# A change to a kernel

A Trainium2 kernel in Tile. Each change is traced through the code before it is run; then its result is given, and at the end why.

## The inputs

From the reference program:

~~~python
D_MODEL = 1024
BATCH = 1
SEQ = 256
DEPTH = 1
HEAD_DIM = 64
SWA_HEADS = 4
SWA_KV_HEADS = 2
SWA_WINDOW = 128
SWA_BLOCK = 128
MOBA_HEADS = 4
MOBA_BLOCK = 256
MOBA_TOPK = 3
MOBA_QCHUNK = 64
DN_HEADS = 4
DN_HEAD_DIM = 128
DN_CONV = 4
DN_CHUNK = 64
D_FF = 2816
FFN_CONV = 3
NORM_EPS = 1e-6
NEG_INF = -1e30
SWA_Q = SWA_HEADS * HEAD_DIM
SWA_KV = SWA_KV_HEADS * HEAD_DIM
MOBA_W = MOBA_HEADS * HEAD_DIM
DN_W = DN_HEADS * DN_HEAD_DIM
MIX_WIDTH = SWA_Q + MOBA_W + DN_W
IN_SPLIT_SIZES = (SWA_Q, SWA_KV, SWA_KV, MOBA_W, MOBA_W, MOBA_W, 3 * DN_W, DN_W, DN_HEADS, DN_HEADS)
IN_WIDTH = SWA_Q + 2 * SWA_KV + 3 * MOBA_W + 4 * DN_W + 2 * DN_HEADS
kernel_name = 'hybrid_swa_moba_gdn_block'
_drawn_inputs = setup_inputs
def setup_inputs(seed: int = 0) -> dict:
    key = jax.random.key(seed)
    ks = jax.random.split(key, 16)
    f32 = jnp.float32
    def nrm(k, shape, scale):
        return jax.random.normal(k, shape, f32) * scale
    dt = jnp.exp(jax.random.uniform(ks[6], (DEPTH, DN_HEADS), f32)
                 * (math.log(0.1) - math.log(0.001)) + math.log(0.001))
    return {
        'x': nrm(ks[0], (BATCH, SEQ, D_MODEL), 1.0),
        'mix_pre_norm': 1.0 + nrm(ks[1], (DEPTH, D_MODEL), 0.05),
        'w_in': nrm(ks[2], (DEPTH, D_MODEL, IN_WIDTH), D_MODEL ** -0.5),
        'swa_sinks': nrm(ks[3], (DEPTH, SWA_HEADS), 0.5),
        'dn_conv_w': nrm(ks[4], (DEPTH, DN_CONV, 3 * DN_W), DN_CONV ** -0.5),
        'dn_a_log': jnp.log(jax.random.uniform(ks[5], (DEPTH, DN_HEADS), f32, 1.0, 16.0)),
        'dn_dt_bias': dt + jnp.log(-jnp.expm1(-dt)),
        'dn_norm': 1.0 + nrm(ks[7], (DEPTH, DN_HEAD_DIM), 0.05),
        'w_out': nrm(ks[8], (DEPTH, MIX_WIDTH, D_MODEL), MIX_WIDTH ** -0.5),
        'mix_post_norm': 1.0 + nrm(ks[9], (DEPTH, D_MODEL), 0.05),
        'ffn_pre_norm': 1.0 + nrm(ks[10], (DEPTH, D_MODEL), 0.05),
        'w_up': nrm(ks[11], (DEPTH, D_MODEL, 2 * D_FF), D_MODEL ** -0.5),
        'ffn_conv_w': nrm(ks[12], (DEPTH, FFN_CONV, 2 * D_FF), FFN_CONV ** -0.5),
        'ffn_conv_b': nrm(ks[13], (DEPTH, 2 * D_FF), 0.02),
        'w_down': nrm(ks[14], (DEPTH, D_FF, D_MODEL), D_FF ** -0.5),
        'ffn_post_norm': 1.0 + nrm(ks[15], (DEPTH, D_MODEL), 0.05),
    }
def setup_inputs(seed=0):
    import zlib
    import numpy as np
    out = dict(_drawn_inputs(seed))
    spreads = {}
    factors = {'ffn_conv_b': 3.456}
    for name, (base, spread) in spreads.items():
        noise = np.random.default_rng([zlib.crc32(name.encode()), seed]).standard_normal(out[name].shape)
        drawn = base * np.exp(spread * noise) if base else spread * noise
        out[name] = __import__('jax').numpy.asarray(drawn.astype(out[name].dtype))
    for name, factor in factors.items():
        out[name] = (out[name] * factor).astype(out[name].dtype)
    return out
~~~

## The kernel

This version passes the check below. Parts that the changes do not touch are left out, as marked.

~~~python
from contextlib import ExitStack
import concourse.bass as bass
import concourse.tile as tile
from concourse import mybir
from concourse._compat import with_exitstack
F32 = mybir.dt.float32
F32R = mybir.dt.float32r
I32 = mybir.dt.int32
AF = mybir.ActivationFunctionType
ALU = mybir.AluOpType
AX = mybir.AxisListType
P = 128
S = 256
NT = S // P
D = 1024
KT = D // P
H = 4
FF = 2816
NP = FF // P
EPS = 1e-6
BIG = 1e30
N_GDN = 12
N_ATT = 7
W_BVA = 392
PRM = 48 + 44 * 4 + 1
C_ID, C_U, C_MC, C_LV = 0, 128, 256, 384
C_AB = C_LV + 6 * 32
C_SL = C_AB + 512
C_W = C_SL + 4
HL = 6
CH_M = 1024
NEWT = 0
PLAN = """
g0 x g1 g2 G g3 n d0 a0 a1 d1 k g4 i a2 g5 p0 g6 g7 I2 A1 v1 I3 g8 g9 I4 g10 I5 j A0 g11 v0 J r0 r1 q z0 c z1 X C o0 o1 a3 a4 a5 t1 a6 t0 p1 v2 t2 t3 v3
"""
CH_F = 256
FL = 6
TM = 3
BORD = "00 01 02 10 11 12 20 21 22 30 31 32"
WARM = 12
CH_B = W_BVA
WO = "40 41 50 51 60 00 10 20 30 70 u u 610 710 010 110 210 310 | 611 711 011 111 | 211 311"
LATE = 5
SP = [0, 0, 4, 4]
@with_exitstack
def hybrid_block(ctx: ExitStack, tc, a):
    nc = tc.nc
    V, A, G, T = nc.vector, nc.scalar, nc.gpsimd, nc.tensor
    cp = ctx.enter_context(tc.tile_pool(name="cp", bufs=1))
    wp = ctx.enter_context(tc.tile_pool(name="wp", bufs=3))
    ps = ctx.enter_context(tc.tile_pool(name="ps", bufs=4, space=bass.MemoryType.PSUM))
    def mm(name):
        return ps.tile([P, 512], F32, tag="mm", name=name)
    def sm(name):
        return ps.tile([P, 512], F32, tag="sm", name=name)
    def v4(t):
        return t.rearrange("p (h c) -> p h c", h=H)
    def hs(t, h):
        return t[:, h * P:(h + 1) * P]
    def newton(pool, w, n, name):
        r = pool.tile([P, n], F32, tag=f"nr{n}", name=f"{name}_r")
        V.tensor_scalar(r.bitcast(I32), w.bitcast(I32), -0.5, 1597463007.0 - 2.0 ** 22 - 2.0 ** 31, ALU.mult, ALU.add)
        t = pool.tile([P, n], F32, tag=f"nt{n}", name=f"{name}_t")
        for _ in range(3):
            if NEWT == 0:
                V.tensor_tensor(t, r, r, ALU.mult)
                V.tensor_tensor(t, t, w, ALU.mult)
                V.scalar_tensor_tensor(r, t, 1.5, r, ALU.subtract, ALU.mult)
            elif NEWT == 1:
                G.tensor_tensor(t, r, r, ALU.mult)
                G.tensor_tensor(t, t, w, ALU.mult)
                V.scalar_tensor_tensor(r, t, 1.5, r, ALU.subtract, ALU.mult)
            else:
                G.tensor_tensor(t, r, r, ALU.mult)
                G.tensor_tensor(t, t, w, ALU.mult)
                G.tensor_scalar(t, t, 1.5, None, ALU.subtract)
                G.tensor_tensor(r, t, r, ALU.mult)
        return r
    def rms_scale(pool, parts, name, meanwhile=None):
        w0 = pool.tile([P, 1], F32, tag="nw0", name=f"{name}_w0")
        V.tensor_scalar(w0, parts[0], -0.5 / D, -0.5 * EPS, ALU.mult, ALU.add)
        w = pool.tile([P, 1], F32, tag="nw", name=f"{name}_w")
        V.scalar_tensor_tensor(w, parts[1], -0.5 / D, w0, ALU.mult, ALU.add)
        s = pool.tile([P, 1], F32, tag="ns", name=f"{name}_s")
        A.activation(s, w, AF.Sqrt, scale=-2.0)
        if meanwhile:
            meanwhile()
        r = pool.tile([P, 1], F32, tag="nr", name=f"{name}_r")
        V.reciprocal(r, s)
        t = pool.tile([P, 1], F32, tag="nt", name=f"{name}_t")
        V.tensor_scalar(t, r, r, w, ALU.mult, ALU.mult)
        V.scalar_tensor_tensor(r, t, 1.5, r, ALU.add, ALU.mult)
        return r
    def warm(pool, func, src, name):
        t = pool.tile([P, 1], F32, name=name)
        A.activation(t, src, func, scale=0.0)
    def two(pool, tag, name):
        return [pool.tile([P, 1], F32, tag=f"{tag}{j}", name=f"{name}{j}") for j in range(2)]
    def load(src, name):
        w = src.shape[1] * (src.shape[2] if len(src.shape) == 3 else 1)
        raw = wp.tile([P, 2048], F32, tag="raw", name=f"{name}_raw")
        nc.sync.dma_start(raw[:, :w], src)
        return raw
    def split(raw, c, step, name, chunk=1024, pool=None, tag="", bufs=None):
        pool, bufs = pool or wp, bufs or HL
        hi = pool.tile([P, 1024], F32R, tag=f"{tag}hi", bufs=bufs, name=f"{name}_hi{c}")
        lo = pool.tile([P, 1024], F32R, tag=f"{tag}lo", bufs=bufs, name=f"{name}_lo{c}")
        for b in range(0, step, chunk):
            e = min(b + chunk, step)
            A.copy(hi[:, b:e], raw[:, c + b:c + e])
            V.tensor_tensor(lo[:, b:e], raw[:, c + b:c + e], hi[:, b:e].bitcast(F32), ALU.subtract)
        return hi, lo
    def load_split(src, w, name, *rest, raw=None):
        raw = load(src, name) if raw is None else raw
        step = w // 2 if w > 1024 else w
        return [split(raw, c, step, name, *rest) for c in range(0, w, step)]
    def split_evac(hi, lo, src, scale=None):
        if scale is None:
            return A.copy(hi, src), V.tensor_tensor(lo, src, hi.bitcast(F32), ALU.subtract)
        return (A.activation(hi, src, AF.Copy, scale=scale),
                V.scalar_tensor_tensor(lo, src, scale, hi.bitcast(F32), ALU.mult, ALU.subtract))
    cst = cp.tile([P, C_W], F32, name="cst")
    prm = cp.tile([P, PRM], F32, name="prm")
    row = cp.tile([P, 12], F32, name="row")
    xt = [cp.tile([P, D], F32, name=f"xt{n}") for n in range(NT)]
    zero = cp.tile([P, 1], F32, name="zero")
    G.memset(zero, 0.0)
    bias = cst[:, C_AB:C_AB + 512].rearrange("p (g c) -> p g c", g=2)
    qsc = cst[:, C_SL:C_SL + 4]
    ident = cst[:, C_ID:C_ID + P]
    umat = cst[:, C_U:C_U + P]
    cw = prm[:, 0:48].rearrange("p (c w) -> p c w", w=4)
    fw = prm[:, 48:48 + 176].rearrange("p (c w) -> p c w", w=4)
    dnn = prm[:, PRM - 1:PRM]
    sinks, alog, dtb = row[:, 0:4], row[:, 4:8], row[:, 8:12]
    hT_hi = cp.tile([P, KT, S], F32R, name="hT_hi")
    hT_lo = cp.tile([P, KT, S], F32R, name="hT_lo")
    mT_hi = cp.tile([P, KT, S], F32R, name="mT_hi")
    mT_lo = cp.tile([P, KT, S], F32R, name="mT_lo")
    def norm_transpose(src, r, w, xn, n, name):
        pts = []
        for j in range(2):
            c = slice(j * 512, (j + 1) * 512)
            V.scalar_tensor_tensor(xn[:, c], src[:, c], r, w[j], ALU.mult, ALU.mult)
            pts.append(sm(f"{name}_p{n}{j}"))
            for q in range(4):
                T.transpose(hs(pts[j], q), xn[:, (4 * j + q) * P:(4 * j + q + 1) * P], ident)
        return pts
    def h_evac(pts, n, j):
        ks, ts = slice(4 * j, 4 * j + 4), slice(n * P, (n + 1) * P)
        pt = v4(pts[j])
        A.copy(hT_hi[:, ks, ts], pt)
        V.tensor_tensor(hT_lo[:, ks, ts], pt, hT_hi[:, ks, ts].bitcast(F32), ALU.subtract)
    def passes(hi, lo, hhi, hlo):
        return ((hi, hhi), (hi, hlo), (lo, hhi))
    def proj_cm(pt, w):
        hi, lo = w
        i = 0
        for k in range(KT):
            for x, h in passes(hi, lo, hT_hi, hT_lo):
                T.matmul(pt[:, :S], x[:, k * P:(k + 1) * P], h[:, k, :], start=(i == 0), stop=(i == 3 * KT - 1))
                i += 1
    def proj_tm(pt, ws, n, wd):
        i = 0
        for k in range(KT):
            (hi, lo), c = ws[k // 2], k % 2 * wd
            for x, h in passes(hi, lo, hT_hi, hT_lo):
                T.matmul(pt[:, :wd], h[:, k, n * P:(n + 1) * P], x[:, c:c + wd],
                         start=(i == 0), stop=(i == 3 * KT - 1))
                i += 1
    with ExitStack() as mctx:
        mp = mctx.enter_context(tc.tile_pool(name="mp", bufs=1))
        kp = mctx.enter_context(tc.tile_pool(name="kp", bufs=2))
        pre = mp.tile([P, KT], F32, name="pre")
        nc.scalar.dma_start(pre, a["pre"])
        ones = mp.tile([P, P], F32, name="ones")
        G.memset(ones, 1.0)
        fx = [mp.tile([P, 2 * (S + W_BVA)], F32, tag=t, name=f"fx{k}") for k, t in enumerate(("R", "gb", "DL", "L"))]
        for k in range(KT // 2):
            nc.sync.dma_start(fx[k], a["fx"][:, k, :])
        early = {"wg0": load(a["wg"][:, 0:2].rearrange("p t c -> p (t c)"), "wg0")}
        nc.sync.dma_start(cst[:, 0:P], a["cst"][:, 0:P])
        nc.sync.dma_start(prm, a["prm"])
        nc.sync.dma_start(row, a["row"].to_broadcast([P, 12]))
        nc.sync.dma_start(cst[:, P:], a["cst"][:, P:])
        def weights(src, c, total, per, store, name):
            if c == len(store):
                k = min(per, total - c)
                store.extend(load_split(src[:, c:c + k].rearrange("p t c -> p (t c)"), k * src.shape[2], name, CH_M,
                                        raw=early.pop(name, None)))
        R = mp.tile([P, NT, H, P], F32, tag="R", name="R")
        kT = mp.tile([P, H, S], F32, name="kT")
        qT = mp.tile([P, H, S], F32, name="qT")
        vT = mp.tile([P, H, S], F32, tag="vz", name="vT")
        Ef = mp.tile([P, 8, P], F32, name="Ef")
        gb = mp.tile([P, NT, H, P], F32, tag="gb", name="gb")
        DL = mp.tile([P, NT, H, P], F32, tag="DL", name="DL")
        L = mp.tile([P, NT * H, P], F32, tag="L", name="L")
        kd = mp.tile([P, H, P], F32, name="kd")
        kb = mp.tile([P, H, P], F32, name="kb")
        va = mp.tile([P, NT, 384], F32, name="va")
        ba = mp.tile([P, NT, 8], F32, name="ba")
        wz, wg, wa = [], [], []
        rx = mp.tile([P, NT], F32, name="rx")
        rh = mp.tile([P, NT], F32, name="rh")
        rbc = mp.tile([P, S], F32, name="rbc")
        pt = [mm(f"pb{n}") for n in range(NT)]
        with tc.manual_schedule(engines={V.engine, A.engine, T.engine}):
            warm(cp, AF.Sqrt, zero, "warm_s")
            idle = mm("idle")
            for i in range(WARM):
                T.matmul(hs(idle, i % 4), ones, ones, start=True, stop=True)
            w, sq = [], []
            for j in range(KT // 2):
                xs = fx[j][:, 0:2 * S]
                sq.append(kp.tile([P, 2 * S], F32, tag="jk", name=f"n1_sq{j}"))
                G.tensor_tensor(sq[j], xs, xs, ALU.mult)
                if 0 < j < KT // 2 - 1:
                    G.tensor_tensor(sq[j], sq[j - 1], sq[j], ALU.add)
                for k in (2 * j, 2 * j + 1):
                    x = xs[:, k % 2 * S:(k % 2 + 1) * S]
                    A.activation(hT_hi[:, k, :], x, AF.Copy, scale=pre[:, k:k + 1])
                    V.scalar_tensor_tensor(hT_lo[:, k, :], x, pre[:, k:k + 1], hT_hi[:, k, :].bitcast(F32),
                                           ALU.mult, ALU.subtract)
                w.append(split(fx[j], 2 * S, 2 * W_BVA, f"wb{j}", CH_B))
            V.tensor_tensor(sq[-1], sq[-2], sq[-1], ALU.add)
            order = BORD.split()
            for s in order:
                k, i = 2 * int(s[0]), int(s[1])
                x, h = passes(*w[k // 2], hT_hi, hT_lo)[i]
                for b in range(2):
                    for n in range(NT):
                        T.matmul(pt[n][:, :W_BVA], h[:, k + b, n * P:(n + 1) * P], x[:, b * W_BVA:(b + 1) * W_BVA],
                                 start=(s == order[0] and b == 0), stop=(s == order[-1] and b == 1))
            ss = sm("p_ss")
            for j in range(2):
                T.matmul(ss[:, :S], ones, sq[-1][:, j * S:(j + 1) * S], start=(j == 0), stop=(j == 1))
            rw = kp.tile([P, S], F32, tag="cv", name="rw")
            V.tensor_scalar(rw, ss[:, :S], -0.5 / D, -0.5 * EPS, ALU.mult, ALU.add)
            rs = kp.tile([P, S], F32, tag="th", name="rs")
            A.activation(rs, rw, AF.Sqrt, scale=-2.0)
            V.reciprocal(rbc, rs)
            V.tensor_tensor(rs, rbc, rbc, ALU.mult)
            V.tensor_tensor(rs, rs, rw, ALU.mult)
            V.scalar_tensor_tensor(rbc, rs, 1.5, rbc, ALU.add, ALU.mult)
        def token_rows():
            pr = sm("p_r")
            for n in range(NT):
                T.transpose(hs(pr, n), rbc[:, n * P:(n + 1) * P], ident)
            V.tensor_copy(rx, pr[:, :NT * P].rearrange("p (n c) -> p n c", n=NT)[:, :, 0])
            G.tensor_scalar(rh, rx, 0.5, None, ALU.mult)
            for n in range(NT):
                V.tensor_scalar(ba[:, n, :], pt[n][:, 384:392], rx[:, n:n + 1], None, ALU.mult)
                A.activation(va[:, n, :], pt[n][:, :384], AF.Copy, scale=rx[:, n:n + 1])
        def x_rows():
            for n in range(NT):
                nc.sync.dma_start(xt[n], a["x"][n * P:(n + 1) * P, :])
        def gdn(c):
            weights(a["wg"], c, N_GDN, 2, wg, f"wg{c}")
            pt = mm(f"pg{c}")
            proj_cm(pt, wg[c])
            m = kp.tile([P, S], F32, tag="cm", name=f"cm{c}")
            V.tensor_tensor(m, pt[:, :S], rbc, ALU.mult)
            t = kp.tile([P, S], F32, tag="cv", name=f"cv{c}")
            A.activation(t, m, AF.Copy, scale=cw[:, c, 3:4])
            for s in range(1, 4):
                V.scalar_tensor_tensor(t[:, s:], m[:, :S - s], cw[:, c, 3 - s:4 - s], t[:, s:],
                                       ALU.mult, ALU.add)
            th = kp.tile([P, S], F32, tag="th", name=f"th{c}")
            A.activation(th, t, AF.Tanh, scale=0.5)
            V.scalar_tensor_tensor((kT, qT, vT)[c // 4][:, c % 4, :], th, 1.0, t, ALU.add, ALU.mult)
        aT = mp.tile([P, N_ATT, S], F32, name="aT")
        def att(c):
            weights(a["wa"], c, N_ATT, 2, wa, f"wa{c}")
            pt = mm(f"pa{c}")
            proj_cm(pt, wa[c])
            if c in (0, 1, 3, 4):
                i = c if c < 2 else c - 1
                V.scalar_tensor_tensor(aT[:, c, :], pt[:, :S], qsc[:, i:i + 1], rbc, ALU.mult, ALU.mult)
            else:
                V.tensor_tensor(aT[:, c, :], pt[:, :S], rbc, ALU.mult)
        ident_r = mp.tile([P, P], F32R, name="ident_r")
        mask_r = mp.tile([P, P], F32R, name="mask_r")
        dn5 = mp.tile([P, 1], F32, name="dn5")
        nsk = mp.tile([P, H], F32, name="nsk")
        def gt(name, pool=kp):
            return pool.tile([P, NT, H], F32, name=name)
        beta, g = gt("g_beta", mp), gt("g_g", mp)
        gc = mp.tile([P, 2, NT, H], F32, name="gc")
        kd_e = mp.tile([P, H], F32, name="kd_e")
        eg1 = mp.tile([P, H], F32, name="eg1")
        def gates():
            G.tensor_copy(ident_r, ident)
            G.tensor_copy(mask_r, cst[:, C_MC:C_MC + P])
            y, th, ab, ex = gt("g_y"), gt("g_th"), gt("g_ab"), gt("g_ex")
            G.tensor_tensor(y, ba[:, :, 4:8], dtb.unsqueeze(1).to_broadcast([P, NT, H]), ALU.add)
            A.activation(th, ba[:, :, 0:4], AF.Tanh, scale=0.5)
            G.tensor_scalar(beta, th, 0.5, 0.5, ALU.mult, ALU.add)
            V.scalar_tensor_tensor(ab, y, -1.0, y, ALU.mult, ALU.min)
            A.activation(ex, ab, AF.Exp)
            ea = kp.tile([P, H], F32, name="g_ea")
            A.activation(ea, alog, AF.Exp)
            s1, s2, po = gt("g_s1"), gt("g_s2"), gt("g_po")
            G.tensor_scalar(s1, ex, 2.0, None, ALU.add)
            V.reciprocal(s1, s1)
            G.tensor_tensor(s1, ex, s1, ALU.mult)
            G.tensor_tensor(s2, s1, s1, ALU.mult)
            G.tensor_scalar(po, s2, 1.0 / 15, None, ALU.mult)
            for d in (13, 11, 9, 7, 5, 3):
                V.scalar_tensor_tensor(po, po, 1.0 / d, s2, ALU.add, ALU.mult)
            V.scalar_tensor_tensor(po, po, 1.0, s1, ALU.add, ALU.mult)
            G.tensor_scalar(y, y, 0.0, None, ALU.max)
            V.scalar_tensor_tensor(po, po, 2.0, y, ALU.mult, ALU.add)
            V.scalar_tensor_tensor(g, po, -1.0, ea.unsqueeze(1).to_broadcast([P, NT, H]), ALU.mult, ALU.mult)
            V.tensor_copy(gb, g.unsqueeze(3).to_broadcast([P, NT, H, P]))
            pc = sm("p_gc")
            g8 = g.rearrange("p n h -> p (n h)")
            T.matmul(pc[:, 0:8], umat, g8, start=True, stop=True)
            T.matmul(pc[:, 8:16], ones, g8, start=True, stop=True)
            V.tensor_copy(gc.rearrange("p a n h -> p (a n h)"), pc[:, :16])
            kd_in = kp.tile([P, H], F32, name="kd_in")
            G.tensor_tensor(kd_in, gc[:, 1, 0], gc[:, 0, 0], ALU.subtract)
            A.activation(kd_e, kd_in, AF.Exp)
            A.activation(eg1, gc[:, 0, 1], AF.Exp)
        def decays(n):
            pg = sm(f"p_gr{n}")
            T.matmul(pg, ident_r, mask_r.unsqueeze(1).to_broadcast([P, H, P]), start=True, stop=False)
            for h in range(H):
                T.matmul(hs(pg, h), gb[:, n, h, :], umat, start=False, stop=(h == H - 1))
            for h in range(H):
                A.activation(DL[:, n, h, :], hs(pg, h), AF.Exp, bias=gc[:, 0, n, h:h + 1], scale=-1.0)
        ssk = mp.tile([P, NT * H], F32, name="ssk")
        bk = mp.tile([P, 8], F32, name="bk")
        bp = mp.tile([P, 8], F32, name="bp")
        hb = mp.tile([P, 8], F32, name="hb")
        kbs = mp.tile([P, H], F32, name="kbs")
        def keys():
            pks = []
            for n in range(NT):
                pk = sm(f"p_kt{n}")
                pks.append(pk)
                for h in range(H):
                    T.transpose(hs(pk, h), kT[:, h, n * P:(n + 1) * P], ident)
                for h in range(H):
                    j = kp.tile([P, P], F32, tag="junk", name=f"jk{n}{h}")
                    A.activation(j, hs(pk, h), AF.Square, accum_out=ssk[:, n * H + h:n * H + h + 1])
            rw = kp.tile([P, 8], F32, name="rk_w")
            G.tensor_scalar(rw, ssk, 0.5, 2 * EPS, ALU.mult, ALU.add)
            rk = newton(kp, rw, 8, "rk")
            G.tensor_tensor(bk, beta.rearrange("p n h -> p (n h)"), rk, ALU.mult)
            G.tensor_tensor(bp, bk, rk, ALU.mult)
            for n in range(NT):
                pG = sm(f"p_G{n}")
                for h in range(H):
                    kk = kT[:, h, n * P:(n + 1) * P]
                    T.matmul(hs(pG, h), kk, kk, start=True, stop=True)
                for h in range(H):
                    s = n * H + h
                    V.scalar_tensor_tensor(L[:, s, :], hs(pG, h), bp[:, s:s + 1], DL[:, n, h, :],
                                           ALU.mult, ALU.mult)
            G.tensor_scalar(hb, bk, 0.5, None, ALU.mult)
            V.scalar_tensor_tensor(kbs, bp[:, 4:8], -1.0, eg1, ALU.mult, ALU.mult)
            for h in range(H):
                A.activation(kd[:, h, :], hs(pks[0], h), AF.Copy, scale=kd_e[:, h:h + 1])
                A.activation(kb[:, h, :], hs(pks[1], h), AF.Copy, scale=kbs[:, h:h + 1])
        lv = cst[:, C_LV:C_LV + 6 * 32].rearrange("p (m c) -> p m c", m=6)
        Q = [slice(32 * q, 32 * q + 32) for q in range(4)]
        inv = dict(Ef=Ef)
        def lvb(i):
            return lv[:, i:i + 1, :].to_broadcast([P, 8, 32])
        def blk(tag, name, bufs=2):
            return kp.tile([P, 8, 32], F32, tag=tag, bufs=bufs, name=name)
        def c8(t):
            return t[:, :256].rearrange("p (s c) -> p s c", s=8)
        def inv1():
            Ef = inv["Ef"]
            G.memset(Ef, 0.0)
            D64 = inv["D64"] = mp.tile([64, 8, 64], F32, tag="qd", name="D64")
# ... lines 379 to 385 left out
            M = blk("Mb", "M1")
            V.tensor_tensor(M, Lc, lvb(1), ALU.mult)
            Dc = inv["D"] = blk("Dc", "Dc1")
            V.tensor_tensor(Dc, lvb(0), M, ALU.subtract)
            Ec = inv["E"] = blk("Ec", "Ec1", 1)
            V.transpose(Ec, Dc)
        def inv2(i):
            Dc, Ec = inv["D"], inv["E"]
            M = blk("Mb", f"M{i}")
            V.tensor_tensor(M, inv["Lc"], lvb(i), ALU.mult)
            pY = sm(f"p_Y{i}")
            for s in range(8):
                for sl in Q:
                    T.matmul(pY[sl, s * 32:s * 32 + 32], M[sl, s, :], Ec[sl, s, :], start=True, stop=True)
            Y = blk("Yc", f"Y{i}", 1)
            A.copy(Y, c8(pY))
            pD = sm(f"p_D{i}")
            for s in range(8):
                for sl in Q:
                    T.matmul(pD[sl, s * 32:s * 32 + 32], Y[sl, s, :], Dc[sl, s, :], start=True, stop=True)
            Dn = inv["D"] = blk("Dc", f"Dc{i}")
            V.tensor_tensor(Dn, Dc, c8(pD), ALU.subtract)
            En = inv["E"] = blk("Ec", f"Ec{i}", 1)
            V.transpose(En, Dn)
        def inv32():
            Dc, Ec, Ef, D64 = inv["D"], inv["E"], inv["Ef"], inv["D64"]
            pY = sm("p_Y32")
            for t in range(2):
                up, dn = Q[2 * t], Q[2 * t + 1]
                for s in range(8):
                    T.matmul(pY[up, s * 32:s * 32 + 32], L[dn, s, up], Ec[dn, s, :], start=True, stop=True)
            Y = blk("Yc", "Y32", 1)
            V.tensor_copy(Y[Q[0]], c8(pY)[Q[0]])
# ... lines 419 to 424 left out
            for sl in Q[:2]:
                A.copy(D64[sl, :, sl], Dc[sl])
            pE = sm("p_E32")
            for t in range(2):
                up = Q[2 * t]
                for s in range(8):
                    T.matmul(pE[up, s * 32:s * 32 + 32], Dc[up, s, :], Y[up, s, :], start=True, stop=True)
            for s in range(8):
                T.matmul(pE[32:64, s * 32:s * 32 + 32], Y[0:32, s, :], Dc[0:32, s, :], start=True, stop=True)
            pEv = c8(pE)
            V.tensor_scalar(Ef[64:96, :, 96:128], pEv[64:96], -1.0, None, ALU.mult)
            A.mul(D64[32:64, :, 0:32], pEv[32:64], -1.0)
            V.tensor_scalar(Ef[0:32, :, 32:64], pEv[0:32], -1.0, None, ALU.mult)
        def inv64():
            Ef, D64 = inv["Ef"], inv["D64"]
            pY = sm("p_Y64")
            for s in range(8):
                T.matmul(pY[0:64, s * 64:s * 64 + 64], L[64:128, s, 0:64], Ef[64:128, s, 64:128],
                         start=True, stop=True)
            Y64 = mp.tile([64, 8, 64], F32, name="Y64")
            A.copy(Y64, pY[0:64].rearrange("p (s c) -> p s c", s=8))
            pE = sm("p_E64")
            for s in range(8):
                T.matmul(pE[0:64, s * 64:s * 64 + 64], D64[:, s, :], Y64[:, s, :], start=True, stop=True)
            A.mul(Ef[0:64, :, 64:128], pE[0:64].rearrange("p (s c) -> p s c", s=8), -1.0)
        ssq = mp.tile([P, 8], F32, name="ssq_q")
        def intra(n):
# ... lines 452 to 463 left out
            for h in range(H):
                j = kp.tile([P, P], F32, tag="junk", name=f"jq{n}{h}")
# ... lines 466 to 468 left out
        def qdec():
            pg = sm("p_grow")
            for h in range(H):
                T.matmul(hs(pg, h), gb[:, 1, h, :], umat, start=True, stop=True)
            qd = inv["qd"] = mp.tile([P, H, P], F32, tag="qd", name="qd")
            A.activation(qd.rearrange("p h c -> p (h c)"), pg, AF.Exp)
            V.tensor_tensor(qd, qd, qT[:, :, P:2 * P], ALU.mult)
        def rhs(n):
            pv = sm(f"p_vt{n}")
            for h in range(H):
                T.transpose(hs(pv, h), vT[:, h, n * P:(n + 1) * P], ident)
            for h in range(H):
                s = n * H + h
                A.activation(R[:, n, h, :], hs(pv, h), AF.Copy, scale=hb[:, s:s + 1])
        def chunk0():
            Ef = inv["Ef"]
            Yt = inv["Yt"] = mp.tile([P, NT, H, P], F32, tag="gb", name="Yt")
            ws_ = mp.tile([P, 2, H, P], F32, tag="L", name="w1St")
# ... lines 487 to 499 left out
        def chunk1():
            Ef, Yt, w1, St = inv["Ef"], inv["Yt"], inv["w1"], inv["St"]
            py = sm("p_y1")
            for h in range(H):
                T.matmul(hs(py, h), Ef[:, H + h, :], R[:, 1, h, :], start=True, stop=False)
                T.matmul(hs(py, h), w1[:, h, :], St[:, h, :], start=False, stop=True)
            A.copy(Yt[:, 1], v4(py))
        zg = mp.tile([P, NT, H, P], F32, tag="vz", name="zg")
        def zgate(n):
            for c in range(0, KT, 4):
                if n == 0:
                    wz.extend(load_split(a["wz"][:, c:c + 4].rearrange("p k c -> p (k c)"), 2048, f"wz{c}", CH_M))
            pz = mm(f"pz{n}")
            proj_tm(pz, wz, n, 512)
            zt = kp.tile([P, 512], F32, tag="jk", name=f"zt{n}")
            A.activation(zt, pz, AF.Tanh, scale=rh[:, n:n + 1])
            V.scalar_tensor_tensor(zg[:, n].rearrange("p h c -> p (h c)"), zt, 1.0, pz, ALU.add, ALU.mult)
        sso = mp.tile([P, 8], F32, name="sso")
        def outs(n):
            Yt, St, qd = inv["Yt"], inv["St"], inv["qd"]
            po = sm(f"p_o{n}")
            for h in range(H):
                if n:
                    T.matmul(hs(po, h), qd[:, h, :], St[:, h, :], start=True, stop=False)
                T.matmul(hs(po, h), DL[:, n, h, :], Yt[:, n, h, :], start=(n == 0), stop=True)
            for h in range(H):
                s = n * H + h
                j = kp.tile([P, P], F32, tag="junk", name=f"jo{s}")
                A.activation(j, hs(po, h), AF.Square, accum_out=sso[:, s:s + 1])
            fv = kp.tile([P, H], F32, tag="fv", name=f"fv{n}")
            V.scalar_tensor_tensor(fv, sso[:, n * H:n * H + H], 0.5 / P, ssq[:, n * H:n * H + H], ALU.mult, ALU.add)
            f = newton(kp, fv, H, f"f{n}")
            V.tensor_scalar(f, f, rx[:, n:n + 1], None, ALU.mult)
            for h in range(H):
                V.scalar_tensor_tensor(zg[:, n, h, :], hs(po, h), f[:, h:h + 1], zg[:, n, h, :], ALU.mult, ALU.mult)
        def gdn_out(h):
            pt = sm(f"p_ot{h}")
            for n in range(NT):
                T.transpose(hs(pt, n), zg[:, n, h, :], ident)
            split_evac(mT_hi[:, 4 + h, :], mT_lo[:, 4 + h, :], pt[:, :S], dn5)
        soft = {}
        def qk(grp, h):
            if grp == 0:
                return h % 2, 2, 64 * (h // 2)
            return 3 + h // 2, 5 + h // 2, 64 * (h % 2)
        def probs(grp):
            pr = kp.tile([P, H, 384], F32, tag="pr", name=f"pr{grp}", bufs=1)
            nm = kp.tile([P, H, 2], F32, tag="nm", name=f"nm{grp}")
            den = kp.tile([P, H, 2], F32, tag="den", name=f"den{grp}")
            soft[grp] = pr, den
            for h in range(H):
                qi, ki, r = qk(grp, h)
                pt = sm(f"ps{grp}{h}")
                T.matmul(pt[:, 0:128], aT[r:r + 64, qi, 0:128], aT[r:r + 64, ki, 0:128], start=True, stop=True)
                T.matmul(pt[:, 128:384], aT[r:r + 64, qi, 128:256], aT[r:r + 64, ki, 0:256], start=True, stop=True)
                b = bias[:, grp, :]
                for n, (o0, o1, b0) in enumerate(((0, 128, 128), (128, 384, 0))):
                    V.tensor_tensor_reduce(out=pr[:, h, o0:o1], in0=pt[:, o0:o1], in1=b[:, b0:256],
                                           scale=2.0 ** -(2 * h + 1 + grp),
                                           scalar=(nsk[:, h:h + 1] if grp == 0 else BIG), op0=ALU.add, op1=ALU.min,
                                           accum_out=nm[:, h, n:n + 1])
                    A.activation(pr[:, h, o0:o1], pr[:, h, o0:o1], AF.Exp, bias=nm[:, h, n:n + 1],
                                 scale=-1.0, accum_out=den[:, h, n:n + 1])
            if grp == 0:
                es = kp.tile([P, H, 2], F32, name="es")
                V.tensor_tensor(es, nm, sinks.unsqueeze(2).to_broadcast([P, H, 2]), ALU.add)
                A.activation(es, es, AF.Exp)
                V.tensor_tensor(den, den, es, ALU.add)
            V.reciprocal(den, den)
            for h in range(H):
                V.tensor_scalar(pr[:, h, 0:128], pr[:, h, 0:128], den[:, h, 0:1], None, ALU.mult)
                V.tensor_scalar(pr[:, h, 128:384], pr[:, h, 128:384], den[:, h, 1:2], None, ALU.mult)
        def att_out(grp, hp):
            pr = soft[grp][0]
            pv = sm(f"pv{grp}{hp}")
            for hh in range(2):
                h = 2 * hp + hh
                pp = sm(f"pp{grp}{h}")
                T.transpose(pp[:, 0:128], pr[:, h, 0:128], ident)
                T.transpose(pp[:, 128:256], pr[:, h, 128:256], ident)
                T.transpose(pp[:, 256:384], pr[:, h, 256:384], ident)
                pT = kp.tile([P, 384], F32, tag="pT", name=f"pT{grp}{h}")
                A.copy(pT, pp[:, :384])
                vc = (h // 2) * 64 if grp == 0 else 128 + h * 64
                o = slice(64 * hh, 64 * hh + 64)
                T.matmul(pv[o, 0:256], va[:, 0, vc:vc + 64], pT[:, 0:256], start=True, stop=False)
                T.matmul(pv[o, 128:256], va[:, 1, vc:vc + 64], pT[:, 256:384], start=False, stop=True)
            kt = 2 * grp + hp
            split_evac(mT_hi[:, kt, :], mT_lo[:, kt, :], pv[:, :S])
        def consts():
            G.tensor_scalar(dn5, dnn, 0.5, None, ALU.mult)
            G.tensor_scalar(nsk, sinks, -1.0, None, ALU.mult)
        steps = dict(g=gdn, a=att, z=zgate, G=gates, d=decays, k=keys, i=inv1, I=inv2, j=inv32, J=inv64,
                     A=intra, q=qdec, r=rhs, c=chunk0, C=chunk1, o=outs, t=gdn_out, p=probs,
                     x=token_rows, X=x_rows,
                     v=lambda x: att_out(x // 2, x % 2), n=consts)
        for step in PLAN.split():
            steps[step[0]](*(int(x) for x in [step[1:]] if x))
        den = soft[1][1]
    fp = ctx.enter_context(tc.tile_pool(name="fp", bufs=1, reuse_waits="tile"))
    fk = ctx.enter_context(tc.tile_pool(name="fk", bufs=2, reuse_waits="tile"))
    def load_up(i):
        return load_split(a["wu"][i], 2048, f"wu{i}", CH_F if i < TM else 1024, *((fp, "f", FL) if i != TM else ()))
    wu, wd = [], []
    def load_down(i):
        wd.extend(load_split(a["wd"][:, i:i + 2].rearrange("p k c -> p (k c)"), 2048, f"wd{i}", 1024 if i else CH_F))
    def down_acc(acc, w, m, n, j, first, last):
        ms, c = slice(n * P, (n + 1) * P), slice(j * 512, (j + 1) * 512)
        for i, (x, y) in enumerate(passes(*w, *m)):
            T.matmul(acc[n][j], y[:, ms], x[:, c], start=(first and i == 0), stop=(last and i == 2))
    warm(cp, AF.Sqrt, den[:, H - 1, 1:2], "warm0")
    pm = [[mm(f"pm{n}{j}") for j in range(2)] for n in range(NT)]
    wo = {}
    seen = [[0] * 2 for _ in range(NT)]
    def w_out(steps):
        for st in steps.split():
            if st == "u":
                wu.append(load_up(len(wu)))
                continue
            k, n = int(st[0]), int(st[1])
            if k not in wo:
                c0 = k - k % 2
                wo[c0], wo[c0 + 1] = load_split(a["wo"][:, c0:c0 + 2].rearrange("p k c -> p (k c)"), 2048, f"wo{c0}", CH_M)
            for j in (int(st[2]),) if st[2:] else range(2):
                down_acc(pm, wo[k], (mT_hi[:, k, :], mT_lo[:, k, :]), n, j, seen[n][j] == 0, seen[n][j] == KT - 1)
                seen[n][j] += 1
    w_out(WO.split("|")[0])
    wrow = fp.tile([P, 2, D], F32, name="wrow")
    nc.sync.dma_start(wrow, a["post"].to_broadcast([P, 2, D]))
    halves = (slice(0, 512), slice(512, 1024))
    def post_sq(pt, sq, name, j):
        jk = fk.tile([P, 512], F32, tag="jk", name=f"{name}jk{j}")
        A.activation(jk, pt[j], AF.Square, accum_out=sq[j])
    def post_w(pt, wr, dst, j):
        V.tensor_tensor(dst[:, halves[j]], pt[j], wr[:, halves[j]], ALU.mult)
# ... lines 635 to 637 left out
    def up_tokens(i, n):
        pt = mm(f"pt{i}{n}")
        for j in range(2):
            hi, lo = wu[i][j]
            for s, (x, h) in enumerate(((hi, hT_hi), (lo, hT_hi), (hi, hT_lo))):
                for k in range(4):
                    T.matmul(pt[:, :256], h[:, 4 * j + k, n * P:(n + 1) * P], x[:, k * 256:(k + 1) * 256],
                             start=(j + s + k == 0), stop=(j + s + k == 6))
        tm_up[i, n] = pt
    def up_tokens_out(i, n):
        ev = fk.tile([P, 256], F32, name=f"tu{i}{n}", bufs=1)
        A.copy(ev, tm_up[i, n][:, :256])
        tm_up[i, n] = ev
    pu = {}
    def up_products(i):
        if i >= len(wu):
            wu.append(load_up(i))
        for j in range(2):
            c = 2 * i + j
            pt = sm(f"pu{c}")
            if i >= TM:
                proj_cm(pt, wu[i][j])
            else:
                for n in range(NT):
                    T.transpose(hs(pt, n), tm_up[i, n][:, j * P:(j + 1) * P], ident)
            pu[c] = pt
    def up_gate(i):
        us = []
        for j in range(2):
            c = 2 * i + j
            t = fk.tile([P, S], F32, tag=f"u{j}", name=f"u{c}")
            A.activation(t, pu[c][:, :S], AF.Identity, scale=fw[:, c, 2:3], bias=fw[:, c, 3:4])
            for s in range(1, 3):
                V.scalar_tensor_tensor(t[:, s:], pu[c][:, :S - s], fw[:, c, 2 - s:3 - s], t[:, s:], ALU.mult, ALU.add)
            us.append(t)
        ge = fk.tile([P, S], F32, tag="ge", name=f"ge{i}")
        A.activation(ge, us[0], AF.Gelu_apprx_tanh)
        V.tensor_tensor(ge, ge, us[1], ALU.mult)
        ghi, glo = mT_hi[:, i % KT, :], mT_lo[:, i % KT, :]
        ends[:] = split_evac(ghi, glo, ge)
        gT[i] = (ghi, glo)
    x2 = [fp.tile([P, D], F32, name=f"x2{n}") for n in range(NT)]
    sqm = [two(fk, "sq", f"msq{n}") for n in range(NT)]
    sq2 = [two(fk, "sr", f"n2_sq{n}") for n in range(NT)]
    xw = [fk.tile([P, D], F32, tag="big", name=f"xw{n}") for n in range(NT)]
    wpre = [wrow[:, 1, c] for c in halves]
    def resid(n, meanwhile=None, then=None):
        r = rms_scale(fk, sqm[n], f"m{n}", meanwhile)
        for j, c in enumerate(halves):
            V.scalar_tensor_tensor(x2[n][:, c], x2[n][:, c], r, xt[n][:, c], ALU.mult, ALU.add)
            jk = fk.tile([P, 512], F32, tag="jk", name=f"n2_j{n}{j}")
            A.activation(jk, x2[n][:, c], AF.Square, accum_out=sq2[n][j])
        return rms_scale(fk, sq2[n], f"n2{n}", then)
    spread = []
    if len(wu) < TM:
        raw = load(a["wu"][TM - 1], f"wu{TM - 1}")
        pieces = [(fp.tile([P, 1024], F32R, tag="fhi", bufs=FL, name=f"wux_hi{c}"),
                   fp.tile([P, 1024], F32R, tag="flo", bufs=FL, name=f"wux_lo{c}")) for c in range(2)]
# ... lines 696 to 698 left out
    def some(n):
        for _ in range(min(n, len(spread))):
            hi, lo, src = spread.pop(0)
            A.copy(hi, src)
            V.tensor_tensor(lo, src, hi.bitcast(F32), ALU.subtract)
# ... lines 704 to 744 left out
    py = [[mm(f"py{n}{j}") for j in range(2)] for n in range(NT)]
    def down(i, ns=range(NT), js=range(2)):
        if i == len(wd):
            load_down(i)
        for n in ns:
            for j in js:
                down_acc(py, wd[i], gT[i], n, j, i == 0, i == NP - 1)
# ... lines 752 to 764 left out
    with tc.manual_schedule(engines={V.engine, A.engine, T.engine}):
# ... lines 766 to 774 left out
        for n in range(NT):
            ot = fk.tile([P, D], F32, tag="big", name=f"ot{n}")
            sq = two(fk, "sq", f"fsq{n}")
            def weigh(j):
                post_w(py[n], wlast, ot, j)
# ... lines 780 to 790 left out
    def cm(w, cols):
        t = w[:, cols].reshape(KT, P, -1, P)
        return np.ascontiguousarray(t.transpose(1, 2, 0, 3).reshape(P, -1, D))
    def tm(w):
        return np.ascontiguousarray(w.reshape(-1, P, w.shape[1]).transpose(1, 0, 2))
    def pp(v):
        return v.reshape(-1, P).T
# ... lines 798 to 833 left out
def kernel(**inputs):
    import concourse.bacc as _bacc
    from concourse.bass_utils import run_bass_kernel_spmd as _run
    arrays = _pack(inputs)
    nc = _bacc.Bacc("TRN2", target_bir_lowering=False, num_devices=1)
    a = {n: nc.dram_tensor(n, v.shape, mybir.dt.from_np(v.dtype), kind="ExternalInput").ap() for n, v in arrays.items()}
    a["out"] = nc.dram_tensor("out", (S, D), F32, kind="ExternalOutput").ap()
    with tile.TileContext(nc) as tc:
        hybrid_block(tc, a)
    r = _run(nc, [arrays], core_ids=[0])
    return r.results[0]["out"].reshape(1, S, D)
~~~

## The check

Each version is built for the chip and then run in the instruction-level simulator with its race detector on. The run must end, and the outputs must be finite and agree with the reference within bounds. A version can fail by a data race, a semaphore race, a deadlock, NaN or inf, wrong values, a read of memory that it has not written, or a refusal by the build. The simulator fills memory that was never written with NaN and refuses most reads of bytes that still belong to an earlier tile. Tile gives a tile its slot at its first write; tiles of one tag take their slots in the order in which the code first writes them, while other ready work may be reordered; a deadlock over slots is found when the kernel is built. The race detector takes semaphore waits and drains, with what follows from them, as order. Queue order serves between TensorE's matmuls and transposes, except in the row-tile case below; on another engine it does not order a compute instruction's write after an earlier compute instruction's read, whatever the distance. It also counts as data races, when nothing orders them, two engines on one PSUM bank and 32-partition quadrant, reads included; two matmuls from different row tiles of one tiling mode into one bank and quadrant; and two Pool instructions in which different Q7 cores both read or both write the same 16 partitions, the cores being counted from each operand's start partition. A wait on an engine's compute instruction covers its earlier compute instructions. Most reads of SBUF or PSUM bytes last written under another tensor's name are refused, padding included.

## Change 1, to the kernel above

~~~diff
--- before.py
+++ after.py
@@ -31,7 +31,7 @@
 CH_M = 1024
 NEWT = 0
 PLAN = """
-g0 x g1 g2 G g3 n d0 a0 a1 d1 k g4 i a2 g5 p0 g6 g7 I2 A1 v1 I3 g8 g9 I4 g10 I5 j A0 g11 v0 J r0 r1 q z0 c z1 X C o0 o1 a3 a4 a5 t1 a6 t0 p1 v2 t2 t3 v3
+g0 g1 g2 G g3 n d0 a0 a1 d1 k g4 i a2 g5 p0 g6 g7 I2 A1 v1 I3 g8 g9 I4 g10 I5 j A0 g11 v0 J r0 r1 q z0 c z1 C o0 o1 a3 a4 a5 t1 a6 t0 p1 v2 t2 t3 v3
 """
 CH_F = 256
 FL = 6
@@ -179,6 +179,8 @@
         for k in range(KT // 2):
             nc.sync.dma_start(fx[k], a["fx"][:, k, :])
         early = {"wg0": load(a["wg"][:, 0:2].rearrange("p t c -> p (t c)"), "wg0")}
+        for n in range(NT):
+            nc.sync.dma_start(xt[n], a["x"][n * P:(n + 1) * P, :])
         nc.sync.dma_start(cst[:, 0:P], a["cst"][:, 0:P])
         nc.sync.dma_start(prm, a["prm"])
         nc.sync.dma_start(row, a["row"].to_broadcast([P, 12]))
@@ -210,20 +212,34 @@
             idle = mm("idle")
             for i in range(WARM):
                 T.matmul(hs(idle, i % 4), ones, ones, start=True, stop=True)
-            w, sq = [], []
+            w = []
             for j in range(KT // 2):
                 xs = fx[j][:, 0:2 * S]
-                sq.append(kp.tile([P, 2 * S], F32, tag="jk", name=f"n1_sq{j}"))
-                G.tensor_tensor(sq[j], xs, xs, ALU.mult)
-                if 0 < j < KT // 2 - 1:
-                    G.tensor_tensor(sq[j], sq[j - 1], sq[j], ALU.add)
                 for k in (2 * j, 2 * j + 1):
                     x = xs[:, k % 2 * S:(k % 2 + 1) * S]
                     A.activation(hT_hi[:, k, :], x, AF.Copy, scale=pre[:, k:k + 1])
                     V.scalar_tensor_tensor(hT_lo[:, k, :], x, pre[:, k:k + 1], hT_hi[:, k, :].bitcast(F32),
                                            ALU.mult, ALU.subtract)
                 w.append(split(fx[j], 2 * S, 2 * W_BVA, f"wb{j}", CH_B))
-            V.tensor_tensor(sq[-1], sq[-2], sq[-1], ALU.add)
+            weights(a["wg"], 0, N_GDN, 2, wg, "wg0")
+            sq1 = mp.tile([P, 2, NT], F32, name="sq1")
+            for n in range(NT):
+                for j in range(2):
+                    jk = kp.tile([P, 512], F32, tag="jk", name=f"n1_j{n}{j}")
+                    A.activation(jk, xt[n][:, j * 512:(j + 1) * 512], AF.Square, accum_out=sq1[:, j, n:n + 1])
+            rw = kp.tile([P, NT], F32, name="rw")
+            V.tensor_scalar(rw, sq1[:, 0], -0.5 / D, -0.5 * EPS, ALU.mult, ALU.add)
+            V.scalar_tensor_tensor(rw, sq1[:, 1], -0.5 / D, rw, ALU.mult, ALU.add)
+            rs = kp.tile([P, NT], F32, name="rs")
+            A.activation(rs, rw, AF.Sqrt, scale=-2.0)
+            V.reciprocal(rx, rs)
+            V.tensor_tensor(rs, rx, rx, ALU.mult)
+            V.tensor_tensor(rs, rs, rw, ALU.mult)
+            V.scalar_tensor_tensor(rx, rs, 1.5, rx, ALU.add, ALU.mult)
+            dg = kp.tile([P, NT, P], F32, name="dg")
+            for n in range(NT):
+                V.tensor_scalar(dg[:, n, :], ident, rx[:, n:n + 1], None, ALU.mult)
+            V.tensor_scalar(rh, rx, 0.5, None, ALU.mult)
             order = BORD.split()
             for s in order:
                 k, i = 2 * int(s[0]), int(s[1])
@@ -232,33 +248,20 @@
                     for n in range(NT):
                         T.matmul(pt[n][:, :W_BVA], h[:, k + b, n * P:(n + 1) * P], x[:, b * W_BVA:(b + 1) * W_BVA],
                                  start=(s == order[0] and b == 0), stop=(s == order[-1] and b == 1))
-            ss = sm("p_ss")
-            for j in range(2):
-                T.matmul(ss[:, :S], ones, sq[-1][:, j * S:(j + 1) * S], start=(j == 0), stop=(j == 1))
-            rw = kp.tile([P, S], F32, tag="cv", name="rw")
-            V.tensor_scalar(rw, ss[:, :S], -0.5 / D, -0.5 * EPS, ALU.mult, ALU.add)
-            rs = kp.tile([P, S], F32, tag="th", name="rs")
-            A.activation(rs, rw, AF.Sqrt, scale=-2.0)
-            V.reciprocal(rbc, rs)
-            V.tensor_tensor(rs, rbc, rbc, ALU.mult)
-            V.tensor_tensor(rs, rs, rw, ALU.mult)
-            V.scalar_tensor_tensor(rbc, rs, 1.5, rbc, ALU.add, ALU.mult)
         def token_rows():
             pr = sm("p_r")
             for n in range(NT):
-                T.transpose(hs(pr, n), rbc[:, n * P:(n + 1) * P], ident)
-            V.tensor_copy(rx, pr[:, :NT * P].rearrange("p (n c) -> p n c", n=NT)[:, :, 0])
-            G.tensor_scalar(rh, rx, 0.5, None, ALU.mult)
+                T.matmul(hs(pr, n), ones, dg[:, n, :], start=True, stop=True)
+            V.tensor_copy(rbc, pr[:, :S])
             for n in range(NT):
                 V.tensor_scalar(ba[:, n, :], pt[n][:, 384:392], rx[:, n:n + 1], None, ALU.mult)
                 A.activation(va[:, n, :], pt[n][:, :384], AF.Copy, scale=rx[:, n:n + 1])
-        def x_rows():
-            for n in range(NT):
-                nc.sync.dma_start(xt[n], a["x"][n * P:(n + 1) * P, :])
         def gdn(c):
             weights(a["wg"], c, N_GDN, 2, wg, f"wg{c}")
             pt = mm(f"pg{c}")
             proj_cm(pt, wg[c])
+            if c == 0:
+                token_rows()
             m = kp.tile([P, S], F32, tag="cm", name=f"cm{c}")
             V.tensor_tensor(m, pt[:, :S], rbc, ALU.mult)
             t = kp.tile([P, S], F32, tag="cv", name=f"cv{c}")
@@ -292,24 +295,25 @@
         def gates():
             G.tensor_copy(ident_r, ident)
             G.tensor_copy(mask_r, cst[:, C_MC:C_MC + P])
-            y, th, ab, ex = gt("g_y"), gt("g_th"), gt("g_ab"), gt("g_ex")
-            G.tensor_tensor(y, ba[:, :, 4:8], dtb.unsqueeze(1).to_broadcast([P, NT, H]), ALU.add)
+            y, th = gt("g_y"), gt("g_th")
+            ab, ex3 = (kp.tile([P, NT + 1, H], F32, name=f"g_{i}") for i in ("ab", "ex"))
+            V.tensor_tensor(y, ba[:, :, 4:8], dtb.unsqueeze(1).to_broadcast([P, NT, H]), ALU.add)
             A.activation(th, ba[:, :, 0:4], AF.Tanh, scale=0.5)
             G.tensor_scalar(beta, th, 0.5, 0.5, ALU.mult, ALU.add)
-            V.scalar_tensor_tensor(ab, y, -1.0, y, ALU.mult, ALU.min)
-            A.activation(ex, ab, AF.Exp)
-            ea = kp.tile([P, H], F32, name="g_ea")
-            A.activation(ea, alog, AF.Exp)
+            V.scalar_tensor_tensor(ab[:, 0:NT], y, -1.0, y, ALU.mult, ALU.min)
+            G.tensor_copy(ab[:, NT], alog)
+            A.activation(ex3, ab, AF.Exp)
+            ex, ea = ex3[:, 0:NT], ex3[:, NT]
             s1, s2, po = gt("g_s1"), gt("g_s2"), gt("g_po")
-            G.tensor_scalar(s1, ex, 2.0, None, ALU.add)
+            V.tensor_scalar(s1, ex, 2.0, None, ALU.add)
             V.reciprocal(s1, s1)
-            G.tensor_tensor(s1, ex, s1, ALU.mult)
-            G.tensor_tensor(s2, s1, s1, ALU.mult)
-            G.tensor_scalar(po, s2, 1.0 / 15, None, ALU.mult)
+            V.tensor_tensor(s1, ex, s1, ALU.mult)
+            V.tensor_tensor(s2, s1, s1, ALU.mult)
+            V.tensor_scalar(po, s2, 1.0 / 15, None, ALU.mult)
             for d in (13, 11, 9, 7, 5, 3):
                 V.scalar_tensor_tensor(po, po, 1.0 / d, s2, ALU.add, ALU.mult)
             V.scalar_tensor_tensor(po, po, 1.0, s1, ALU.add, ALU.mult)
-            G.tensor_scalar(y, y, 0.0, None, ALU.max)
+            V.tensor_scalar(y, y, 0.0, None, ALU.max)
             V.scalar_tensor_tensor(po, po, 2.0, y, ALU.mult, ALU.add)
             V.scalar_tensor_tensor(g, po, -1.0, ea.unsqueeze(1).to_broadcast([P, NT, H]), ALU.mult, ALU.mult)
             V.tensor_copy(gb, g.unsqueeze(3).to_broadcast([P, NT, H, P]))
@@ -319,7 +323,7 @@
             T.matmul(pc[:, 8:16], ones, g8, start=True, stop=True)
             V.tensor_copy(gc.rearrange("p a n h -> p (a n h)"), pc[:, :16])
             kd_in = kp.tile([P, H], F32, name="kd_in")
-            G.tensor_tensor(kd_in, gc[:, 1, 0], gc[:, 0, 0], ALU.subtract)
+            V.tensor_tensor(kd_in, gc[:, 1, 0], gc[:, 0, 0], ALU.subtract)
             A.activation(kd_e, kd_in, AF.Exp)
             A.activation(eg1, gc[:, 0, 1], AF.Exp)
         def decays(n):
@@ -345,10 +349,10 @@
                     j = kp.tile([P, P], F32, tag="junk", name=f"jk{n}{h}")
                     A.activation(j, hs(pk, h), AF.Square, accum_out=ssk[:, n * H + h:n * H + h + 1])
             rw = kp.tile([P, 8], F32, name="rk_w")
-            G.tensor_scalar(rw, ssk, 0.5, 2 * EPS, ALU.mult, ALU.add)
+            V.tensor_scalar(rw, ssk, 0.5, 2 * EPS, ALU.mult, ALU.add)
             rk = newton(kp, rw, 8, "rk")
-            G.tensor_tensor(bk, beta.rearrange("p n h -> p (n h)"), rk, ALU.mult)
-            G.tensor_tensor(bp, bk, rk, ALU.mult)
+            V.tensor_tensor(bk, beta.rearrange("p n h -> p (n h)"), rk, ALU.mult)
+            V.tensor_tensor(bp, bk, rk, ALU.mult)
             for n in range(NT):
                 pG = sm(f"p_G{n}")
                 for h in range(H):
@@ -591,7 +595,6 @@
             G.tensor_scalar(nsk, sinks, -1.0, None, ALU.mult)
         steps = dict(g=gdn, a=att, z=zgate, G=gates, d=decays, k=keys, i=inv1, I=inv2, j=inv32, J=inv64,
                      A=intra, q=qdec, r=rhs, c=chunk0, C=chunk1, o=outs, t=gdn_out, p=probs,
-                     x=token_rows, X=x_rows,
                      v=lambda x: att_out(x // 2, x % 2), n=consts)
         for step in PLAN.split():
             steps[step[0]](*(int(x) for x in [step[1:]] if x))
~~~

### Trace

**Step 1. The hunks in order.**
- `PLAN` loses `x` and `X`.
- The two `xt[n]` loads move up on the sync queue, after `early` and before `cst`.
- The manual block drops the `sq` tiles on Pool. It gains `weights(... "wg0")`, `sq1` (mp), `jk` (kp, 2 slots), `rw`, `rs`, `dg` (kp), and writes of `rx` and `rh`.
- The `ss` PSUM tile, its matmuls and the `[P, S]` Newton chain go.
- `token_rows` now forms `rbc` with a matmul of `ones` by `dg`. `x_rows` goes. `gdn(0)` calls `token_rows`.
- `gates` widens `ab` and `ex3` to three rows and moves Pool operations to V. `keys` moves three Pool operations to V.
- `steps` loses `x` and `X`.

**Step 2. Plan and dictionary.** Does any token still name a removed key? The new string begins `g0 g1 g2 G` and later reads `z1 C o0`. No `x` or `X` remains. `token_rows` takes no arguments and is reached through `if c == 0`.

**Step 3. Early xt.** The tiles are in `cp`, one slot each, with no earlier user and no wait. The first reader is now `A.activation(jk, xt[n]...)` and the later one is `resid`. The loads are traced before both, so Tile puts the DMA wait on the first reader. `a["x"]` is indexed `[n*P:(n+1)*P, :]`, 128 rows of 1024, as it was.

**Step 4. `weights` inside the manual block.** `wg` is defined above as an empty list, so `c == len(store)` is 0 == 0. `k` = 2, `w` = 2048 and step = 1024, which gives two splits from the early raw tile. Could the hi/lo slots jam the block, since the matmuls that release them come later in code? The `w` list takes slots 0 to 3 (`wb0`..`wb3`) and `wg0` takes slots 4 and 5. `HL = 6`, so no split waits for a release. In `gdn(0)`, 0 == 2 is false, so nothing loads twice. `gdn(2)` loads `wg2` into slot 0, whose readers, the `BORD` matmuls, are already traced. The name `wg0` was popped once. No cycle arises.

**Step 5. Block order per engine.** A goes through the hT copies, the splits, four Squares and the Sqrt. V goes through the splits, then `rw`, `rx`, `dg` and `rh`. T goes through the warm matmuls and then `BORD`. V waits for A's Squares and its Sqrt; A waits for V's `rw`. A's earlier work needs only DMA. T needs only hT and `w`. V's `dg` needs `ident`, whose DMA is issued on sync after `xt` and waits for nothing in this block. Every wait points backwards in code order.

**Step 6. The statistics.** `accum_out=sq1[:, j, n:n+1]` fills (0,0), (1,0), (0,1), (1,1), so all four columns are written. `sq1[:, 0]` is `[P, 2]`, matching `rw`. For token t, `rw` = -0.5·(sum/D + EPS), with EPS added once. Sqrt with scale -2 gives the norm and the reciprocal gives r. `rs` = r²·rw ≈ -0.5, and `(rs + 1.5)·r` ≈ r is a Newton step. The old code squared the x part of `fx`. Is that the same x? The fill is in `_pack`, which is left out. The old `ss` chain on unscaled `xs`, with `pre` applied separately and the residual taken from `xt`, fits one unnormalised x in both.

**Step 7. jk ring.** There are four tiles on two slots. Each is written once by A and never read, so the third waits on A's own first. Later `zt` shares the tag with the same `[P, 512]` shape.

**Step 8. Broadcast of r.** `dg[k, n, c]` = ident[k, c]·rx[k, n], and both halves are written. The matmul gives out[m, c] = Σ_k 1·dg[k, n, c] = rx[c, n], which is token n·128 + c on every partition. That is the layout `rbc` needs. Both groups write one bank, columns 0:128 and 128:256. The second start clears bits, not data, and nothing accumulates later; the Trainium skill, PSUM page, states that only bits are cleared. `ones` and `dg` are both F32. V copies `pr[:, :S]`, every column of which is written.

**Step 9. Scope and mm banks.** `gdn` has a local `pt`; does `token_rows` pick up the wrong one? It closes over the enclosing list `pt`, which is not rebound in the printed lines. The mm tiles pb0, pb1, idle and pg0 fill four slots. pg1 takes idle's slot or another one released. pb0 and pb1 are released by `ba` and `va`, traced in `g0` before pg2. The sm ring loses one user. V and A reading one pb bank is a pair that Tile serialises.

**Step 10. First reads.** `rbc` is read by `m` after `token_rows` in g0; `att` starts later. `rx` is read by `ba`, `va` and `outs`, all after the block. `rh` is read by `zgate`. `ba` is written before `G`.

**Step 11. Gates.** `ab` is `[P, 3, 4]`: rows 0 and 1 come from V and row 2 from Pool's copy of `alog` (`row[:, 4:8]`, `[P, 4]`). The Exp reads all twelve. `ea = ex3[:, NT]` is `[P, 4]`, and unsqueezed it broadcasts as before. Do the generator's tiles share a tag? Their names differ, `g_ab` and `g_ex`, just as `xt` with one buffer per name lives twice. All V operands start at partition 0 in SBUF with dtype F32, so two-input V operations share a quadrant. In-place `y`, `s1` and `po` are elementwise with equal patterns.

**Step 12. Keys.** `rw`, `bk` and `bp` are `[P, 8]` on V, with both inputs in SBUF. `ssk` comes from A's accumulators. The arithmetic is unchanged. Removing Pool work removes only its own waits; Tile derives the new ones.

**Step 13. Space.** The growth is `dg` 2 × 1024, `rw` and `rs` about 128, `sq1` 32, `ab`/`ex` 128, less `g_ea` 64: 2272 bytes. The printed sum is:
- `cp`: 46432.
- `wp`: 24576·3 = 73728.
- `mp`: about 58752. That is four fx slots of 5184; kT, qT, vz and Ef 16384; kd and kb 4096; va 3072; aT 7168; qd and Y64 4096; the small tiles.
- `kp`: about 27776.

That gives 206688 before and 208960 after, against about 212,800. About 3,850 bytes are left for tiles in the omitted parts of inv1, intra and chunk0. `inv["Lc"]` is one, at 1024 per slot. The printed lines show no overflow, but the total cannot be closed.

**Step 14. Weighing.** Slot order, PSUM groups, arithmetic and first reads all close. The riskiest new access is V's and T's use of `dg` and `rx` to rebuild `rbc`. It is closed by `T.matmul(hs(pr, n), ones, dg[:, n, :], ...)` before `m` in `gdn(0)`. The remaining doubt is SBUF space in unseen lines, then a reordering effect. The forecast is a pass.

Verdict before the run: it passes the check (chance of passing: 86 in 100).

### Result

The version passed the check. It also gave the right result on a Trainium2 chip.

## Why change 1 passed

A near version read memory that it had not written, or went out of bounds:

~~~text
RuntimeError: Attempt to read data for sbuf tensor rbc_115 (id: 37) accessed memory that's uninitialized
~~~

From that version to this one:

~~~diff
--- before.py
+++ after.py
@@ -32,5 +32,5 @@
 NEWT = 0
 PLAN = """
-g0 x g1 g2 G g3 n d0 a0 a1 d1 k g4 i a2 g5 p0 g6 g7 I2 A1 v1 I3 g8 g9 I4 g10 I5 j A0 g11 v0 J r0 r1 q z0 c z1 C o0 o1 a3 a4 a5 t1 a6 t0 p1 v2 t2 t3 v3
+g0 g1 g2 G g3 n d0 a0 a1 d1 k g4 i a2 g5 p0 g6 g7 I2 A1 v1 I3 g8 g9 I4 g10 I5 j A0 g11 v0 J r0 r1 q z0 c z1 C o0 o1 a3 a4 a5 t1 a6 t0 p1 v2 t2 t3 v3
 """
 CH_F = 256
@@ -261,4 +261,6 @@
             pt = mm(f"pg{c}")
             proj_cm(pt, wg[c])
+            if c == 0:
+                token_rows()
             m = kp.tile([P, S], F32, tag="cm", name=f"cm{c}")
             V.tensor_tensor(m, pt[:, :S], rbc, ALU.mult)
@@ -594,5 +596,4 @@
         steps = dict(g=gdn, a=att, z=zgate, G=gates, d=decays, k=keys, i=inv1, I=inv2, j=inv32, J=inv64,
                      A=intra, q=qdec, r=rhs, c=chunk0, C=chunk1, o=outs, t=gdn_out, p=probs,
-                     x=token_rows,
                      v=lambda x: att_out(x // 2, x % 2), n=consts)
         for step in PLAN.split():
~~~

The easiest place to break is the first read of `rbc`. The manual block used to write it. After the change only `V.tensor_copy(rbc, pr[:, :S])` in `token_rows` does, while `gdn(0)` reads it in `V.tensor_tensor(m, pt[:, :S], rbc, ALU.mult)`. The lines `if c == 0:` and `token_rows()` put the write before that read in the code, and Tile orders the pair from there.

The near version still had the plan `g0 x g1` with `x=token_rows`, so all of `gdn(0)` was traced before `token_rows`. Its message names `rbc_115` as uninitialized. It does not name the reader; the multiply into `m` for `c` = 0 is likely, as the first read in that order. The deciding rule is the checker's: for most reads, memory must be written before it is read. In the original kernel `g0 x` was safe because the manual block had already finished `rbc`.

The value is right too. `ones` times `dg[:, n, :]` sums ident·rx down each column, which leaves rx of token n·128 + c on every partition. `ident` arrives by a DMA that waits for nothing in the block, and `wg0` takes the last two of the six split slots.

The trace in hindsight. Steps 8 and 10 decided it: `rbc` is filled by `token_rows` inside g0, ahead of `m`, and step 14 names this as the riskiest access. Step 5 is false in two places, both harmless. "A's earlier work needs only DMA": A's first instruction is the `warm_s` activation, which reads `zero`, written by `G.memset`. "T needs only hT and `w`": the WARM matmuls read `ones`, also written by `G.memset`. Neither memset waits on the block, so no cycle follows. Step 10 is false where it puts every read of `rx` after the block: the Newton lines, `dg` and `rh` read it inside the block, each after `V.reciprocal(rx, rs)` has written it. Step 11's "All V operands" in SBUF is too wide, since the unchanged copy into `gc` reads PSUM; it has one input, so this is harmless. Step 13's sum recounts to 208960 bytes, about 3,850 under the limit; the fit also rested on left-out lines, and the pass shows that the tiles fit. Step 6 left open whether `fx` and `a["x"]` carry the same x; the correct outputs support that within the check's bounds.

To carry over. When a buffer's write moves out of a shared prologue into a helper, trace the new write against the first read in code order, including a read inside the step that used to run before the helper.
